# A change to a kernel

A Trainium2 kernel in raw Bass. Each change is traced through the code before it is run; then its result is given, and at the end why.

## The inputs

From the reference program:

~~~python
D_MODEL = 1024
BATCH = 1
SEQ = 512
DEPTH = 2
HEAD_DIM = 64
N_TOK_HEADS = 12
N_KV_HEADS = 3
GQA_GROUP = N_TOK_HEADS // N_KV_HEADS
N_MEM_HEADS = 4
N_MEM = 256
Q_W = N_TOK_HEADS * HEAD_DIM
KV_W = N_KV_HEADS * HEAD_DIM
QM_W = N_MEM_HEADS * HEAD_DIM
IN_W = Q_W + 2 * KV_W + QM_W
MIX_WIDTH = Q_W + QM_W
D_FF = -(-8 * D_MODEL // (3 * 256)) * 256
N_MIXERS = 3
BLOCK = 128
A_RADIUS = 128
C_GROUPS = ((128, 1), (512, 4), (2048, 16))
ROPE_THETA = 500000.0
ROPE_DIMS = HEAD_DIM // 4
AXIAL_THETA = 10000.0
GRID_W = 64
EPS = 1e-6
N_A = (DEPTH + 2) // N_MIXERS
N_B = (DEPTH + 1) // N_MIXERS
ATTN_SCALE = HEAD_DIM ** -0.5
DEPTH_2 = 1
RW_HEADS = 8
RW_HEAD_DIM = 64
RW_DIM = RW_HEADS * RW_HEAD_DIM
W_LORA = 64
A_LORA = 64
G_LORA = 128
GN_EPS = 64e-5
MLA_HEADS = 8
QK_NOPE = 64
QK_ROPE = 32
V_HEAD = 64
Q_LORA = 384
KV_LORA = 256
ROPE_THETA_2 = 10000.0
Q_BLOCK = 128
N_GROUPS = 4
EXPERTS_PER_GROUP = 8
N_EXPERTS = N_GROUPS * EXPERTS_PER_GROUP
TOP_K = 2
D_EXPERT = 256
def setup_inputs(seed=0):
    out = dict(first_inputs(seed))
    for name, value in second_inputs(seed + 1).items():
        if name != "x":
            out[name + "_2"] = value
    return out
def setup_inputs(seed=0):
    import zlib
    import numpy as np
    out = dict(_drawn_inputs(seed))
    spreads = {}
    factors = {'mem_norm_g': 2.865,
     'attn_sink': 8.0,
     'qk_norm_g': 7.762,
     'g_ffn_post': 2.87,
     'mix_norm_g_2': 5.446,
     'rw_w_up_2': 27.824,
     'rw_a0_2': 5.454,
     'rw_k_k_2': 24.824,
     'rw_k_a_2': 3.383,
     'rw_gn_w_2': 46.59,
     'rw_gn_b_2': 55.077,
     'mla_g_qa_2': 8.0,
     'mla_g_kva_2': 7.623,
     'ffn_norm_g_2': 14.521,
     'moe_b_group_2': 38.606,
     'moe_b_router_2': 44.701,
     'final_norm_g_2': 7.788}
    for name, (base, spread) in spreads.items():
        noise = np.random.default_rng([zlib.crc32(name.encode()), seed]).standard_normal(out[name].shape)
        drawn = base * np.exp(spread * noise) if base else spread * noise
        out[name] = __import__('jax').numpy.asarray(drawn.astype(out[name].dtype))
    for name, factor in factors.items():
        out[name] = (out[name] * factor).astype(out[name].dtype)
    return out
~~~

## The kernel

This version passes the check below. Parts that the changes do not touch are left out, as marked.

~~~python
from contextlib import ExitStack, nullcontext
import numpy as np
import concourse.bass as bass
from concourse import mybir
F32 = mybir.dt.float32
I32 = mybir.dt.int32
F32R = mybir.dt.float32r
U32 = mybir.dt.uint32
ALU = mybir.AluOpType
ACT = mybir.ActivationFunctionType
AX = mybir.AxisListType.X
P = 128
# ... lines 13 to 49 left out
    up = lambda n: (sc // (2 * n) == tc // (2 * n)) & (sc % (2 * n) < n) & (tc % (2 * n) >= n)
# ... lines 51 to 90 left out
    def up(self, *name):
        self.n += self.step
        self.at[name] = self.n
        self.by.last = (self.sem, self.n)
        return self.sem, self.step
# ... lines 96 to 98 left out
def build(nc, I, out, hn_scr, y_scr, x_scr, consts):
    with ExitStack() as ctx:
# ... lines 101 to 146 left out
        PB = PBf.rearrange("p (b h n) -> p b h n", b=2, h=4)
# ... lines 148 to 169 left out
        def bank(e, key, by, step, of=allb):
            b = of.ids[of.n % len(of.ids)]
            of.n += 1
            if freed[b] is not None:
                e.wait_ge(*freed[b][0][freed[b][1]])
            freed[b] = (by, step)
            key = key if isinstance(key, tuple) else (key,)
            assert key not in seat or not Mark.counting, key
            seat[key] = b
            return ps[b]
        held = lambda *key: ps[seat.get(key, 0) if Mark.counting else seat[key]]
# ... lines 181 to 186 left out
        def tr(e, o, i):
            n = i.shape[0]
            return e.transpose(o, i, ident[0:n, 0:n])
        def p_unread(e, n, of=allb):
            b = of.ids[of.n % len(of.ids)]
            if freed[b] is not None:
                e.wait_ge(*freed[b][0][freed[b][1]])
            for _ in range(n):
                mm(e, ps[b][:, 0:P], ident, ident, True, True)
# ... lines 196 to 248 left out
        def load(e, j):
# ... lines 250 to 257 left out
            for view, src in jobs[j]:
                e.dma_start(view(slot(j)), src).then_inc(*d_ring[j % 3].up(j))
# ... lines 260 to 270 left out
        NORMS = dict(
# ... lines 272 to 278 left out
        def a_norm_tile(e, tag, i):
            src, nt, D_, scr, g, dst = NORMS[tag]
            e.activation(scr(i), src(i), ACT.Square, scale=float(D_ ** -0.5), accum_out=NS[tag][0][:, i:i + 1]).then_inc(
# ... lines 282 to 285 left out
        def v_norm_scaled(e, tag, i):
            src, nt, D_, scr, g, dst = NORMS[tag]
# ... lines 288 to 291 left out
            e.tensor_scalar(scr(i), src(i), rs, None, ALU.mult).then_inc(*v_norm.up(tag, "h", i))
        def v_norm_turned(e, tag, i):
            src, nt, D_, scr, g, dst = NORMS[tag]
            for k0 in range(0, D_ // P, 4):
# ... lines 296 to 298 left out
                e.tensor_tensor(dst[:, k0:k0 + n, i * P:(i + 1) * P], iv, g[:, k0:k0 + n].unsqueeze(2).broadcast_to((P, n, P)),
# ... lines 300 to 309 left out
        def p_norm_tile(e, tag, i):
            src, nt, D_, scr, g, dst = NORMS[tag]
            e.wait_ge(*v_norm[tag, "h", i])
            for k0 in range(0, D_ // P, 4):
                n = min(4, D_ // P - k0)
                bk = bank(e, (tag, i, k0), v_norm, (tag, "out", i, k0))
                for k in range(n):
                    t = tr(e, bk[:, k * P:k * P + P], scr(i)[:, (k0 + k) * P:(k0 + k + 1) * P])
# ... lines 318 to 325 left out
        def a_split(e, hi, view, *name):
            e.wait_ge(*v_half[name])
            e.activation(view(hi[1]), view(hi[0]), ACT.Copy).then_inc(*a_half.up(*name))
# ... lines 329 to 356 left out
        def a_mkv_bank(e, l, i):
            e.wait_ge(*p_mkv["mkv", l, i])
            bk = held("mkv", l, i)
            e.activation(KM[:, i, :], bk[:, 0:256], ACT.Copy).then_inc(*a_mkv.up("km", l, i))
            e.activation(VM[:, i, :], bk[:, 256:512], ACT.Copy).then_inc(*a_mkv.up("vm", l, i))
# ... lines 362 to 374 left out
        def p_mkv_turn(e, l, i, hp):
            bk = bank(e, ("kms", l, i, hp), a_mkv, ("kms", l, i, hp))
            e.wait_ge(*v_mkv["split", l, i, hp])
            for x in range(4):
                t = tr(e, bk[:, x * P:(x + 1) * P], KMH[:, x * P:(x + 1) * P])
            t.then_inc(*p_mkv.up("kms", l, i, hp))
        def a_mkv_turn(e, l, i, hp):
            e.wait_ge(*p_mkv["kms", l, i, hp])
            e.activation(KMS[:, :, 2 * hp:2 * hp + 2, i * P:(i + 1) * P], held("kms", l, i, hp).rearrange(
                "p (v h q) -> p v h q", v=2, h=2), ACT.Copy).then_inc(*a_mkv.up("kms", l, i, hp))
# ... lines 385 to 434 left out
        def p_qkv_first(e):
# ... lines 436 to 450 left out
            tr(e, bank(e, "gains", v_norm, ("gains",))[:, 0:103], GR).then_inc(*p_norm.up("gains"))
# ... lines 452 to 553 left out
        def a_qkv_bank(e, l, i, c):
            c0, n = CHUNKS[c]
            e.wait_ge(*p_qkv["qkv", l, i, c])
            e.activation(QKV[:, i, c0:c0 + n], held("qkv", l, i, c)[:, 0:n], ACT.Copy).then_inc(*a_qkv.up("out", l, i, c))
# ... lines 558 to 617 left out
        def unit(l, g, i):
            u = dict(name=(l, g, i), b=i % 2, scale=SCALE, mask=None, sink=None)
            qs, gb = slice(i * P, (i + 1) * P), g % 2
            if l == 2:
                n = (i + 1) * P
                u.update(n=n, scale=float(MSCALE), mask=k_("causal")[:, 512 - n:512], pt=PTC, o=YMT[:, 2 * g:2 * g + 2, qs],
                         qk=lambda h: [(QTh[0:96, h, qs], KTh[0:96, h, 0:n])],
# ... lines 625 to 639 left out
        def order_of(l, g=None):
            return [(l, g_, i) for g_ in (range(4) if g is None else (g,)) for i in range(4)]
# ... lines 642 to 672 left out
        def a_exps(e, u, old):
# ... lines 674 to 678 left out
            for h in range(4):
                src = PB[:, b, h, 0:n] if u["mask"] is not None else held("s", u["name"], h)[:, 0:n]
                e.activation(PB[:, b, h, 0:n], src, ACT.Exp, bias=ngm[:, h:h + 1], scale=u["scale"],
# ... lines 682 to 692 left out
        def p_turns(e, u):
            e.wait_ge(*a_att["exp", u["name"], 3])
            for k in range(u["n"] // P):
                bk = bank(e, ("t", u["name"], k), v_att if on_vec(k) else a_att, ("pt", u["name"], k))
                for x, h in enumerate((0, 2, 1, 3)):
                    t = tr(e, bk[:, x * P:(x + 1) * P], PB[:, u["b"], h, k * P:(k + 1) * P])
# ... lines 699 to 707 left out
        def a_divisors(e, u, last):
# ... lines 709 to 711 left out
            e.activation(RDEN, held("r", u["name"])[:, 0:256], ACT.Copy).then_inc(*a_att.up("r", u["name"]))
        def turned(u, k):
            return p_att[("turned", u["name"]) if k == u["n"] // P - 1 else ("t", u["name"], k)]
        def a_turns(e, u, old):
            if old:
                e.wait_ge(*p_att["pv", old])
            for k in range(u["n"] // P):
                if not on_vec(k):
                    e.wait_ge(*turned(u, k))
                    e.activation(u["pt"][:, k, :], held("t", u["name"], k), ACT.Copy).then_inc(*a_att.up("pt", u["name"], k))
# ... lines 722 to 737 left out
            if u["own"]:
                for h in range(4):
                    r, m = h % 2, h // 2
                    for k in range(nk):
                        if h == 0:
                            e.wait_ge(*(v_att if on_vec(k) else a_att)["pt", u["name"], k])
                        t = mm(e, bk[64 * r:64 * r + 64, m * P:(m + 1) * P], u["pv"](h, k),
                               u["pt"][:, k, (2 * r + m) * P:(2 * r + m + 1) * P], k == 0, k == nk - 1)
            t.then_inc(*p_att.up("pv", u["name"]))
        def v_out(e, u):
            e.wait_ge(*p_att["pv", u["name"]])
            e.wait_ge(*a_att["r", u["name"]])
            two = lambda ap: ap[:, 0:256].rearrange("p (m q) -> p m q", m=2)
            e.tensor_tensor(u["o"], two(held("o", u["name"])), two(RDEN), ALU.mult).then_inc(*v_att.up("o", u["name"]))
        evac_q = lambda l, g, i: ("q", l, g, i)
        def p_prepare(e, l, g, i):
            hl = HL[i % 2]
            bk = bank(e, ("q", l, g, i), a_att, ("q", l, g, i))
            e.wait_ge(*v_att["ql", l, g, i])
            for h in range(4):
                t = tr(e, bk[:, h * P:(h + 1) * P], hl[:, h * P:(h + 1) * P])
            t.then_inc(*p_att.up("q", l, g, i))
            if g < 3:
                bk = bank(e, ("k", l, g, i), a_att, ("k", l, g, i))
                e.wait_ge(*v_att["kl", l, g, i])
                for v in range(2):
                    t = tr(e, bk[:, v * P:(v + 1) * P], hl[:, 512 + v * P:640 + v * P])
                t.then_inc(*p_att.up("k", l, g, i))
        def hl_before(l, g, i):
            if i >= 2:
                return p_att[("k" if g < 3 else "q"), l, g, i - 2]
            return p_att["k", l, g - 1, i + 2] if g else None
        def v_prepare(e, l, g, i):
            hl = HL[i % 2]
            c0 = 256 * g if g < 3 else 1152
            if g == 3:
                e.wait_ge(*moved(l, i, 2))
            q4 = QKV[:, i, c0:c0 + 256].rearrange("p (h d) -> p h d", h=4)
            o4 = hl[:, 0:512].rearrange("p (h v d) -> p h v d", h=4, v=2)
            if hl_before(l, g, i):
                e.wait_ge(*hl_before(l, g, i))
            e.tensor_scalar(o4[:, :, 0, :].bitcast(I32), q4.bitcast(I32), -4096, None, ALU.bitwise_and).then_inc(
                *v_att.up("qh", l, g, i))
            e.wait_ge(*vec.last)
            e.tensor_tensor(o4[:, :, 1, :], q4, o4[:, :, 0, :], ALU.subtract).then_inc(*v_att.up("ql", l, g, i))
            if g < 3:
                k2 = QKV[:, i, 768 + 64 * g:832 + 64 * g].unsqueeze(1).broadcast_to((P, 2, 64))
                kv = hl[:, 512:768].rearrange("p (v r d) -> p v r d", v=2, r=2)
                e.tensor_scalar(kv[:, 0].bitcast(I32), k2.bitcast(I32), -4096, None, ALU.bitwise_and).then_inc(
                    *v_att.up("kh", l, g, i))
                e.wait_ge(*vec.last)
                e.tensor_tensor(kv[:, 1], k2, kv[:, 0], ALU.subtract).then_inc(*v_att.up("kl", l, g, i))
        def a_prepare(e, l, g, i):
            gb = g % 2
            if g >= 2:
                e.wait_ge(*p_att["s", (l, g - 2, 3), 3])
            e.wait_ge(*p_att["q", l, g, i])
            e.activation(QST[:, gb, :, i * P:(i + 1) * P], held("q", l, g, i).rearrange("p (h q) -> p h q", h=4),
                         ACT.Copy).then_inc(*a_att.up("q", l, g, i))
            if g < 3:
                e.wait_ge(*p_att["k", l, g, i])
                e.activation(KST[:, gb, :, i * P:(i + 1) * P], held("k", l, g, i)[:, 0:256].rearrange(
                    "p (v q) -> p v q", v=2), ACT.Copy).then_inc(*a_att.up("k", l, g, i))
        def prepared_before(n):
            g = n // 4
            return [(g + 1, i) for i in ((0,), (1,) if g else (0, 1), (2, 3), ())[n % 4]] if g < 3 else []
        MEM_AT = {3: (1, 0), 6: (1, 1)}
        def made_ready(e, l, n, prepare, memory):
            for g, i in prepared_before(n):
                prepare(e, l, g, i)
            if n in MEM_AT:
                memory(e, l, *MEM_AT[n])
        def p_attention(e, l, names):
            us = [unit(*n) for n in names]
            for n in range(2):
# ... lines 813 to 818 stand in the diff
                slot_done[T16J[l]] = slot_done[MKV(l)]
                for i in range(NT):
                    e.wait_ge(*moved(l, i, 2))
            for n, u in enumerate(us):
                p_turns(e, u)
                p_divisors(e, u)
                if n + 2 < len(us):
                    if l < 2:
                        made_ready(e, l, n + 2, p_prepare, p_mkv_turn)
                        if (n + 2) % 4 == 0:
                            g = (n + 2) // 4
# ... lines 830 to 837 stand in the diff
            for n in range(ahead):
                v_maxima(e, us[n], None)
                if l < 2:
                    made_ready(e, l, n + 1, v_prepare, v_mkv_split)
            for n, u in enumerate(us):
                v_divide(e, u)
                if ahead == 1 and n + 1 < len(us):
# ... lines 845 to 850 stand in the diff
                if n + 3 < len(us) and l < 2:
                    made_ready(e, l, n + 3, v_prepare, v_mkv_split)
                beside(n)
            v_out(e, us[-1])
        def a_attention(e, l, names, beside=lambda n: None):
            us = [unit(*n) for n in names]
            a_exps(e, us[0], None)
            if l < 2:
                made_ready(e, l, 1, a_prepare, a_mkv_turn)
            for n, u in enumerate(us):
                if n + 1 < len(us):
                    a_exps(e, us[n + 1], before(names, n + 1, 2))
                if n == 0 and l < 2:
                    a_mkv_bank(e, l, 1)
                a_turns(e, u, before(names, n, 1 if l == 2 else 2))
# ... lines 866 to 871 stand in the diff
        OB = [place(f"OB{i}", U0 + 8192 + i * D, D) for i in range(NT)]
        XS = [place(f"XS{i}", U0 + 4096 + i * D, D) for i in range(NT)]
        JB, WT = place("JB", U0 + 12288, D), place("WT", U0 + 18432, D)
        ZH, ZL = both("ZH", U0 + 7168, 4096), both("ZL", U0 + 11264, 4096)
        POST = {}
        for l in range(2):
            POST["wo", l] = dict(o=lambda i: OB[i], junk=lambda i: JB, scr=lambda i: XS[i], g=gcol("g_ffn_pre", l),
                                 split=((T16f, T16r), (HTf, HTr)))
            POST["dn", l] = dict(o=lambda i: T16[:, i], junk=lambda i: T16[:, i], scr=lambda i: PB2 if i % 2 else WT,
                                 g=gcol("g_mix_pre", 1) if l == 0 else gcol("mix_norm_g_2"),
                                 split=(ZH, ZL) if l else None)
        def p_post_turn(e, tag, i, of=allb):
            scr = POST[tag]["scr"](i)
            for q in range(2):
                bk = bank(e, (tag, "T", i, q), v_post, (*tag, "out", i, q), of)
                e.wait_ge(*v_post[(*tag, "normed", i)])
                for k in range(4):
                    t = tr(e, bk[:, k * P:k * P + P], scr[:, (4 * q + k) * P:(4 * q + k + 1) * P])
                t.then_inc(*p_post.up(*tag, "T", i, q))
        def a_post_half(e, tag, h, i):
            junk = POST[tag]["junk"](i)
            e.wait_ge(*p_post[(*tag, "bank", h, i)])
            e.wait_ge(*act.last)
            e.activation(junk[:, 512 * h:512 * h + 512], held(*tag, h, i), ACT.Square, scale=1 / 32.0,
                         accum_out=MS_H[:, 4 * h + i:4 * h + i + 1]).then_inc(*a_post.up(*tag, "half", h, i))
        def v_post_half(e, tag, h, i):
            c = slice(512 * h, 512 * h + 512)
            e.wait_ge(*a_post[(*tag, "half", h, i)])
            e.tensor_tensor(POST[tag]["o"](i)[:, c], held(*tag, h, i), ROW[:, c], ALU.mult).then_inc(
                *v_post.up(*tag, "half", h, i))
        def v_post_out(e, tag, i, q):
            g = POST[tag]["g"]
            e.wait_ge(*p_post[(*tag, "T", i, q)])
            e.tensor_tensor(HT[:, 4 * q:4 * q + 4, i * P:(i + 1) * P], k4(held(tag, "T", i, q)),
                            g[:, 4 * q:4 * q + 4].unsqueeze(2).broadcast_to((P, 4, P)), ALU.mult).then_inc(
                *v_post.up(*tag, "out", i, q))
        tile_of = lambda i: lambda ap: k3(ap)[:, :, i * P:(i + 1) * P]
        def v_post_high(e, tag, i):
            hi, lo = POST[tag]["split"]
            e.tensor_scalar(tile_of(i)(hi[0]).bitcast(I32), tile_of(i)(HTf).bitcast(I32), -4096, None,
                            ALU.bitwise_and).then_inc(*v_half.up(*tag, i, "mask"))
        def v_post_low(e, tag, i):
            hi, lo = POST[tag]["split"]
            e.tensor_tensor(tile_of(i)(lo[1]), tile_of(i)(HTf), tile_of(i)(hi[0]), ALU.subtract).then_inc(
                *v_half.up(*tag, i))
        def v_post_step(e, tag, i, mean_beside=lambda: None, square_beside=lambda: None):
            z, c = POST[tag], slice(i, i + 1)
            late = tag == ("dn", 1)
            if i < NT:
                e.wait_ge(*vec.last)
                e.scalar_tensor_tensor(MS[:, c], MS_H[:, c], eps6, MS_H[:, 4 + i:5 + i], ALU.add, ALU.add).then_inc(
                    *v_post.up(*tag, "mean", i))
                mean_beside()
            if i and not (late and i == 3):
                v_post_out(e, tag, i - 1, 0)
            if i < NT:
                e.wait_ge(*g_pow[(*tag, i)])
                e.scalar_tensor_tensor(X[:, i], z["o"](i), RS[:, c], X[:, i], ALU.mult, ALU.add).then_inc(
                    *v_post.up(*tag, "sum", i))
            if late and i == 3:
                v_post_out(e, tag, i - 1, 0)
            if i:
                v_post_out(e, tag, i - 1, 1)
            if i < NT:
                square_beside()
                e.wait_ge(*a_post[(*tag, "x", i)])
                e.tensor_scalar(MS2[:, c], MS2[:, c], eps6, None, ALU.add).then_inc(*v_post.up(*tag, "mean2", i))
                e.wait_ge(*g_pow[(*tag, "x", i)])
                if i >= 2:
                    e.wait_ge(*p_post[(*tag, "T", i - 2, 1)])
                e.tensor_scalar(z["scr"](i), X[:, i], RS2[:, c], None, ALU.mult).then_inc(*v_post.up(*tag, "normed", i))
            if i and z["split"]:
                e.wait_ge(*vec.last)
                v_post_high(e, tag, i - 1)
                if not late:
# ... lines 947 to 955 left out
        def a_post_step(e, tag, i):
# ... lines 957 to 962 left out
            if i and z["split"]:
                hi = z["split"][0]
                for x in ((), (), (), range(NT))[i - 1] if tag == ("dn", 1) else (i - 1,):
                    e.wait_ge(*v_half[(*tag, x)])
                    e.activation(tile_of(x)(hi[1]), tile_of(x)(hi[0]), ACT.Copy).then_inc(*a_half.up(*tag, x))
# ... lines 968 to 1035 left out
        def a_o_high(e, l, i):
            e.wait_ge(*v_half["O", l, i])
            e.activation(tile_of(i)(T16r), tile_of(i)(T16f), ACT.Copy).then_inc(*a_half.up("O", l, i))
        def a_wo(e, l):
# ... lines 1040 to 1043 left out
            for k in range(4):
                e.wait_ge(*v_half["W", l, k])
                e.activation(WOH[l][k][1], WOH[l][k][0], ACT.Copy).then_inc(*a_half.up("W", l, k))
# ... lines 1047 to 1286 left out
        def a_columns(e):
            first = a_rows(e, 0)
            seen = 0
            for s4, (c0, nc_) in enumerate(ZC):
                for q in range(nc_):
# ... lines 1292 to 1300 left out
                    e.activation(ZI[:, c % 2, 1:513], held("z", c), ACT.Copy).then_inc(*a_z.up("zi", c))
# ... lines 1302 to 1349 left out
        def p_by_token(e, name, src, sel, by, step):
            bk = bank(e, name, by, step, sideb)
            for m in range(4):
                t = mm(e, bk[:, 2 * m:2 * m + 2], src[:, m * P:(m + 1) * P], SEL[sel], True, True)
            t.then_inc(*p_rw.up(*name))
        def p_to_rows(e, name, src, by, step):
            bk = bank(e, name, by, step, sideb)
            for m in range(4):
                t = mm(e, bk[:, m * P:(m + 1) * P], src[:, m * P:(m + 1) * P], ident, True, True)
            t.then_inc(*p_rw.up(*name))
        def p_rows(e, j):
            D_ = SETS[j % 2]
# ... lines 1362 to 1372 left out
            if j == 0:
                p_unread(e, 10, sideb)
# ... lines 1375 to 1381 left out
        def a_rows(e, j):
# ... lines 1383 to 1390 left out
            e.activation(T5, k0_, ACT.Copy, scale=gcol("rw_k_k_2")[:, js]).then_inc(*a_rw.up("kk1", j))
# ... lines 1392 to 1504 left out
        def p_front(e, j):
# ... lines 1506 to 1508 left out
            if j == 0:
                p_unread(e, 6, mainb)
# ... lines 1511 to 1529 left out
            for x, src in enumerate((lambda m: v_[:, m * P:(m + 1) * P], lambda m: KH[:, m * P:(m + 1) * P],
                                     lambda m: BH[:, m * P:(m + 1) * P], lambda m: ARt[:, m, 0:128])):
                bk = bank(e, ("T", j, x), a_rw, ("T", j, x), mainb)
                for m in range(4):
                    t = tr(e, bk[:, m * P:(m + 1) * P], src(m))
# ... lines 1535 to 1546 left out
        def a_front(e, j):
# ... lines 1548 to 1550 left out
            for x, dst in enumerate((VT[j % 2], Kt, Bt)):
                e.wait_ge(*p_rw["T", j, x])
                e.activation(dst, v4(held("T", j, x)), ACT.Copy).then_inc(*a_rw.up("T", j, x))
# ... lines 1554 to 1556 left out
            e.activation(AU.rearrange("p (h m) n -> p m h n", h=2)[:, :, :, 0:64], halves_of(held("T", j, 3)), ACT.Copy).then_inc(
# ... lines 1558 to 1560 left out
            e.activation(AU[:, :, 64:128], i8(held("us", j)), ACT.Copy).then_inc(*a_rw.up("us", j))
# ... lines 1562 to 1590 left out
        def p_middle(e, j):
            GM, Vt = GMS[j % 2], VT[j % 2]
            if j == 0:
                p_unread(e, 8, mainb)
# ... lines 1595 to 1667 left out
        def a_middle(e, j):
            for lv in range(5):
                for q in range(2):
                    e.wait_ge(*p_rw["t1", j, lv, q])
                    e.activation(T1b[:, 4 * q:4 * q + 4, :], held("t1", j, lv, q)[:, 0:256].rearrange("p (i n) -> p i n", i=4),
                                 ACT.Copy).then_inc(*a_rw.up("t1", j, lv, q))
# ... lines 1674 to 1676 left out
            for q in range(2):
                e.wait_ge(*p_rw["pp", j, q])
                e.activation(PP[:, 4 * q:4 * q + 4, :], v4(held("pp", j, q)), ACT.Copy).then_inc(*a_rw.up("pp", j, q))
# ... lines 1680 to 1713 left out
        def p_cq_first(e, of):
            loaded(e, CQJ)
            w = slot_w(384)(slot(CQJ))
            bk = bank(e, ("cq", 0), a_la, ("cq", 0), of)
            for k in range(8):
                t = mm(e, bk[:, 0:384], HT[:, k, 0:P], w[:, k, :], k == 0, k == 7)
                if k == 7:
                    t.then_inc(*p_la.up("cq", 0))
# ... lines 1722 to 1779 left out
                if lv >= 2:
                    e.wait_ge(*p_rw["t1", j, lv - 2, 1])
                elif j:
                    e.wait_ge(*p_rw["t1", j - 1, 4 if lv == 0 else 3, 1])
                e.tensor_tensor(LM[x], GM[:, :, 0:64], k_(f"up{n}").unsqueeze(1).broadcast_to((P, 8, 64)),
                                ALU.mult).then_inc(*g_rw.up("lm", j, lv))
        def together(main, other):
            for _ in main:
                next(other, None)
            for _ in other:
                pass
        def recurrence(e, front, middle, scan, group_norm, rows):
            for _ in front(e, 0):
                pass
            for j in range(4):
                def side(j=j):
                    if j:
                        yield from group_norm(e, j - 1)
                    if j < 3:
                        yield from rows(e, j + 1)
                together(middle(e, j), side())
                together(scan(e, j), front(e, j + 1) if j < 3 else iter(()))
        p_la, v_la, a_la = mark("la_bank", pe), mark("la_step", vec), mark("la_moved", act)
        KF = at("KF", 3200, 3072).rearrange("p (i h d) -> p i h d", i=4, h=8)
        YMT = k3(at("YMT", 6272, 2048))
        QS = at("QS", 8832, 3072).rearrange("p (i h d) -> p i h d", i=4, h=8)
        QTh, KTh = [at(n, c, 2048).rearrange("p (h t) -> p h t", h=4) for n, c in (("QTh", 11904), ("KTh", 13952))]
        VV = at("VV", 22016, 2048).rearrange("p (i h d) -> p i h d", i=4, h=8)
        TMP = at("TMP", 26112, 512)
        GX = both("GX", 0, 4096)
        YR = Z[:, 0:4, :]
        posf = small(4)
        ang, nn, cosm, sinm = [TMP[:, 64 * q:64 * q + 64] for q in range(4)]
        a3 = lambda ap: ap.rearrange("p (i c) -> p i c", i=4)
        even = lambda n: a_la if n % 2 == 0 else v_la
        def v_angles(e):
            ni = TMP[:, 256:320].bitcast(I32)
            def step(name="step"):
                e.wait_ge(*vec.last)
                return v_la.up(name)
            e.wait_ge(*d_small["all"])
            e.wait_ge(*a_rw["e0", 3])
            mk = step()
            e.tensor_copy(posf, posi.bitcast(I32)).then_inc(*mk)
            yield
            mk = step()
            e.tensor_tensor(a3(ang), posf.unsqueeze(2).broadcast_to((P, 4, 16)), k_("invf").unsqueeze(1).broadcast_to((P, 4, 16)),
                            ALU.mult).then_inc(*mk)
            yield
            mk = step()
            e.tensor_scalar(nn, ang, float(1 / (2 * np.pi)), None, ALU.mult).then_inc(*mk)
            yield
            mk = step()
            e.tensor_copy(ni, nn).then_inc(*mk)
            yield
            mk = step()
            e.tensor_copy(nn, ni).then_inc(*mk)
            yield
            c1 = 6.28125
            c2 = float(np.float32(np.round((2 * np.pi - c1) * 2 ** 20) / 2 ** 20))
            c3 = float(2 * np.pi - c1 - c2)
            for c_ in (c1, c2, c3):
                mk = step()
                e.scalar_tensor_tensor(ang, nn, -c_, ang, ALU.mult, ALU.add).then_inc(*mk)
                yield
            pi_ = 3.1415925
            mk = step()
            e.tensor_scalar(ang, ang, pi_, -pi_, ALU.min, ALU.max).then_inc(*mk)
            yield
            mk = step()
            e.tensor_scalar(nn, ang, -1.0, None, ALU.mult).then_inc(*mk)
            yield
            mk = step()
            e.tensor_tensor(nn, nn, ang, ALU.max).then_inc(*mk)
            yield
# ... lines 1855 to 1860 stand in the diff
                w = slot_w(n)(slot(j_))
                for i in range(NT):
                    if (name, i) != ("cq", 0):
                        bk = bank(e, (name, i), even(i), (name, i))
                        for k in range(8):
                            t = mm(e, bk[:, 0:n], HT[:, k, i * P:(i + 1) * P], w[:, k, :], k == 0, k == 7)
                        t.then_inc(*p_la.up(name, i))
                    next(other, None)
                    next(other, None)
                    if name == "ck" and i:
                        p_norm_tile(e, "qd", i - 1)
                slot_done[j_] = (p_la, (name, 3))
            p_norm_tile(e, "qd", 3)
            loaded(e, QUJ)
            w = slot_w(768, 0, 3)(slot(QUJ))
            for i in range(NT):
                e.wait_ge(*v_norm["qd", "out", i, 0])
                for h in range(2):
                    bk = bank(e, ("qu", i, h), even(h), ("qu", i, h))
                    for k in range(3):
                        t = mm(e, bk[:, 0:384], QDT[:, k, i * P:(i + 1) * P], w[:, k, 384 * h:384 * h + 384], k == 0, k == 2)
                    t.then_inc(*p_la.up("qu", i, h))
                p_norm_tile(e, "kd", i)
            slot_done[QUJ] = (p_la, ("qu", 3, 1))
            loaded(e, KVJ)
            w = slot_w(1024, 0, 2)(slot(KVJ))
            for i in range(NT):
                e.wait_ge(*v_norm["kd", "out", i, 0])
                for h in range(2):
                    bk = bank(e, ("kv", i, h), a_la, ("v", i, h))
                    for k in range(2):
# ... lines 1892 to 1912 stand in the diff
            e.activation(cosm, nn, ACT.Sin).then_inc(*a_la.up("cos"))
            for name, dst, n in (("cq", CQ, 384), ("ck", CK, 288)):
                for i in range(NT):
                    if i % 2 == 0:
                        e.wait_ge(*p_la[name, i])
                        e.activation(dst[:, i, :], held(name, i)[:, 0:n], ACT.Copy).then_inc(*a_la.up(name, i))
                    next(other, None)
                    next(other, None)
                    if name == "ck":
                        e.wait_ge(*even(i)["cq", i])
                        a_norm_tile(e, "qd", i)
            for i in range(NT):
                e.wait_ge(*even(i)["ck", i])
                a_norm_tile(e, "kd", i)
            for i in range(NT):
                e.wait_ge(*p_la["qu", i, 0])
                e.activation(QS[:, i, 0:4, :], held("qu", i, 0)[:, 0:384].rearrange("p (h d) -> p h d", h=4),
                             ACT.Copy).then_inc(*a_la.up("qu", i, 0))
            for i in range(NT):
                for h in range(2):
                    e.wait_ge(*p_la["kv", i, h])
                    b4 = held("kv", i, h).rearrange("p (h d) -> p h d", h=4)
                    e.activation(KF[:, i, 4 * h:4 * h + 4, 0:64], b4[:, :, 0:64], ACT.Copy).then_inc(*a_la.up("k", i, h))
# ... lines 1936 to 1948 stand in the diff
                    if i % 2:
                        e.wait_ge(*p_la[name, i])
                        e.tensor_copy(dst[:, i, :], held(name, i)[:, 0:n]).then_inc(*v_la.up(name, i))
                    next(other, None)
                    next(other, None)
                    if name == "ck":
                        v_norm_scaled(e, "qd", i)
                        if i:
                            v_norm_turned(e, "qd", i - 1)
            cb = lambda ap, h: a3(ap).unsqueeze(2).broadcast_to((P, 4, h, 16))
            qv = lambda ap: ap.rearrange("p (i h c) -> p i h c", i=4, h=8)
            v_norm_turned(e, "qd", 3)
            v_norm_scaled(e, "kd", 0)
            e.wait_ge(*a_la["cos"])
            for i in (0, 2):
                e.wait_ge(*a_la["ck", i])
            v_rotate(e, v_la, CK[:, :, 256:272], CK[:, :, 272:288], CK[:, :, 256:272], CK[:, :, 272:288],
                     a3(cosm), a3(sinm), a3(TMP[:, 320:384]), a3(TMP[:, 384:448]), "rope", "k")
            e.wait_ge(*vec.last)
            e.tensor_copy(KF[:, :, :, 64:96], CK[:, :, 256:288].unsqueeze(2).broadcast_to((P, 4, 8, 32))).then_inc(*v_la.up("kf"))
            for i in range(NT):
                v_norm_turned(e, "kd", i)
                if i < 3:
                    v_norm_scaled(e, "kd", i + 1)
                e.wait_ge(*p_la["qu", i, 1])
                e.tensor_copy(QS[:, i, 4:8, :], held("qu", i, 1)[:, 0:384].rearrange("p (h d) -> p h d", h=4)).then_inc(
                    *v_la.up("qu", i, 1))
            e.wait_ge(*a_la["qu", 3, 0])
            v_rotate(e, v_la, QS[:, :, :, 64:80], QS[:, :, :, 80:96], QS[:, :, :, 64:80], QS[:, :, :, 80:96],
                     cb(cosm, 8), cb(sinm, 8), qv(HL[1][:, 0:512]), qv(HL[0][:, 0:512]), "rope", "q")
# ... lines 1979 to 1990 stand in the diff
        MT = k3(ML[0])
        HN = [at("HN0", 25600, 1024), PB2, at("HN2", 24576, 1024), at("HN3", 12928, 1024)]
        ms_n, rs_n = small(4), small(4)
        YLO = (both("YRL", U0, 2048), both("YML", U0 + 6272, 2048))
        YHI = [[both(f"YH{br}{k}", c, 512) for k, c in enumerate(cs)] for br, cs in enumerate((
            (U0 + 26624, U0 + 27136, U0 + 27648, U0 + 8320), (U0 + 26112, U0 + 24576, U0 + 25088, U0 + 25600)))]
        whole = lambda ap: ap
        def y_low(br, k):
            return tuple(a[:, 512 * k:512 * k + 512] for a in YLO[br])
        def b_low(q, a=0, n=2048):
            return tuple(s[:, a:a + n] for s in SL[BRJ(q) % 3])
        def v_y_half(e, br, k):
            e.wait_ge(*vec.last)
            v_split(e, YHI[br][k], y_low(br, k), whole, "y", br, k)
        def a_y_half(e, br, k):
            a_split(e, YHI[br][k], whole, "y", br, k)
        def v_b_half(e, q, a):
            loaded(e, BRJ(q))
            v_split(e, b_low(q, 2048 + 1024 * a, 1024), b_low(q, 1024 * a, 1024), whole, "b", q, a)
        def a_b_half(e, q, a):
            a_split(e, b_low(q, 2048 + 1024 * a, 1024), whole, "b", q, a)
        def v_ahead(e, n):
            if n < 4:
                v_y_half(e, 0, n)
            elif n < 6:
                v_b_half(e, 0, n - 4)
            elif n == 6:
                v_y_half(e, 1, 0)
        def a_ahead(e, n):
            if n < 4:
                a_y_half(e, 0, n)
            elif n < 6:
                a_b_half(e, 0, n - 4)
            elif n == 6:
                a_y_half(e, 1, 0)
        def p_branches(e):
            hh = (k3(GX[1]), k3(HTr))
            for q in range(4):
                for br in range(2):
                    e.wait_ge(*a_half["b", q, br])
                    wb = [slot_w(256, 0, 4)(b_low(q, 1024 * (br + x), 1024)[1]) for x in (2, 0)]
                    for c in range(2):
                        bk = bank(e, ("br", q, c, br), v_ga, ("gated", q, c, br))
                        for k in range(4):
                            if q == 0 and c == 0:
                                e.wait_ge(*a_half["y", br, k])
                            t = mm3(e, bk, [w[:, k, c * P:(c + 1) * P] for w in wb], (YHI[br][k][1], y_low(br, k)[1]),
                                    k == 0, k == 3)
                        t.then_inc(*p_ga.up("br", q, c, br))
                slot_done[BRJ(q)] = (p_ga, ("br", q, 1, 1))
                e.wait_ge(*a_half["w", GTJ(q), 3072])
                if q == 0:
                    e.wait_ge(*a_half["gx", 3])
                wv = halves(GTJ(q))
                for c in range(2):
                    for br in range(2):
                        bk = bank(e, ("ga", q, c, br), a_ga, ("tanh", q, c, br))
                        for k in range(8):
                            o_ = br * 2048 + k * 256 + c * P
                            t = mm3(e, bk, [a[:, o_:o_ + P] for a in wv], [a[:, k, :] for a in hh], k == 0, k == 7)
                        t.then_inc(*p_ga.up("ga", q, c, br))
                slot_done[GTJ(q)] = (p_ga, ("ga", q, 1, 1))
        def a_branches(e):
            for k in range(1, 4):
                a_y_half(e, 1, k)
            a_take(e, GTJ(0), 4096)
            for q in range(4):
                if q < 3:
                    for a in range(2):
                        a_b_half(e, q + 1, a)
                a_take(e, GTJ(q + 1) if q < 3 else OUTJ(0), 4096)
                for c in range(2):
                    for br in range(2):
                        e.wait_ge(*p_ga["ga", q, c, br])
                        if q:
# ... lines 2066 to 2095 left out
        def p_hn_turn(e, i):
            for q in range(2):
                bk = bank(e, ("hn", i, q), v_ou, ("h", i, q))
                e.wait_ge(*v_ou["hn", i])
                for k in range(4):
                    t = tr(e, bk[:, k * P:k * P + P], HN[i][:, (4 * q + k) * P:(4 * q + k + 1) * P])
# ... lines 2102 to 2109 left out
        def p_out(e):
# ... lines 2111 to 2129 left out
            p_unread(e, 10)
# ... lines 2131 to 2237 left out
        def p_router(e):
            p_unread(e, 13)
# ... lines 2240 to 2246 left out
            p_unread(e, 8)
            p_places(e, "idx", 0, 16, "unused")
            p_unread(e, 20)
# ... lines 2250 to 2493 left out
        def p_expert_x(e, n):
            xg = XG[par(n)]
            for hf in range(2):
                bk = bank(e, ("xT", n, hf), v_mo, ("xT", n, hf), of_block(n))
                e.wait_ge(*d_gat[par(n)][n])
                for k in range(4):
                    t = tr(e, bk[:, k * P:(k + 1) * P], xg.rearrange("p (q k) -> p k q", k=8)[:, 4 * hf + k, :])
# ... lines 2501 to 2529 left out
        def a_last_places(e, x):
            e.wait_ge(*p_fin["places", x])
            for q in range(2):
                e.activation(WL[x][q], held("places", x)[:, 256 * q:256 * q + 256].rearrange("p (i t) -> p i t", i=2),
                             ACT.Copy).then_inc(*a_fin.up("places", x, q))
# ... lines 2535 to 2574 left out
        def p_expert_down(e, n):
            a, aT = ACTB[n % 2], AT_[n % 2]
            if n == LAST - 1:
                p_unread(e, 8)
# ... lines 2579 to 2583 left out
            for k in range(2):
                t = tr(e, bk[:, k * P:(k + 1) * P], a.rearrange("p (q k) -> p k q", k=2)[:, k, :])
# ... lines 2586 to 2596 left out
        def a_expert_down(e, n):
            e.wait_ge(*p_mo["aT", n])
            e.activation(AT_[n % 2], held("aT", n)[:, 0:256].rearrange("p (k t) -> p k t", k=2), ACT.Copy).then_inc(
                *a_mo.up("aT", n))
            if n == LAST:
                e.wait_ge(*p_mo["y", n])
                e.activation(YL[0], held("y", n, 0), ACT.Copy).then_inc(*a_mo.up("y", n, 0))
                e.wait_ge(*p_mo["down", n])
                e.activation(YL[1], held("y", n, 1), ACT.Copy).then_inc(*a_mo.up("y", n, 1))
# ... lines 2606 to 2609 left out
            e.activation(YB[par(n)][:, 0:512], held("y", n, 0), ACT.Copy).then_inc(*a_mo.up("y", n, 0))
# ... lines 2611 to 2736 left out
        def sync(e):
# ... lines 2738 to 2748 left out
            for dst, v in rows[:2]:
                e.dma_start(dst, v).then_inc(*d_first.up("gains"))
# ... lines 2751 to 2756 left out
            for dst, v in rows[2:]:
                e.dma_start(dst, v).then_inc(*d_gain.up("all"))
# ... lines 2759 to 2768 left out
            def row(src, *name):
                e.dma_start(ROW, src.partition_broadcast(P)).then_inc(*d_row.up(*name))
# ... lines 2771 to 2792 left out
        def tensor(e):
            e.wait_ge(*d_first["gains"])
            tr(e, bank(e, "gc", v_norm, ("gc",))[:, 0:16], GR[0:16]).then_inc(*p_norm.up("gc"))
            for l in range(2):
                p_qkv_second(e) if l else p_qkv_first(e)
                e.wait_ge(*a_att["k", l, 0, 3])
                p_attention(e, l, order_of(l))
# ... lines 2800 to 2811 left out
        def vector(e):
# ... lines 2813 to 2815 left out
            for l in range(2):
# ... lines 2817 to 2820 left out
                v_attention(e, l, order_of(l))
# ... lines 2822 to 2831 left out
        def scalar(e):
# ... lines 2833 to 2838 left out
            for l in range(2):
# ... lines 2840 to 2843 left out
                a_attention(e, l, order_of(l))
# ... lines 2845 to 2921 left out
~~~

## The check

Each version is built for the chip and then run in the instruction-level simulator with its race detector on. The run must end, and the outputs must be finite and agree with the reference within bounds. A version can fail by a data race, a semaphore race, a deadlock, NaN or inf, wrong values, a read of memory that it has not written, or a refusal by the build. The simulator fills memory that was never written with NaN and refuses most reads of bytes that still belong to an earlier tile. The race detector takes semaphore waits and drains, with what follows from them, as order. Queue order serves between TensorE's matmuls and transposes, except in the row-tile case below; on another engine it does not order a compute instruction's write after an earlier compute instruction's read, whatever the distance. It also counts as data races, when nothing orders them, two engines on one PSUM bank and 32-partition quadrant, reads included; two matmuls from different row tiles of one tiling mode into one bank and quadrant; and two Pool instructions in which different Q7 cores both read or both write the same 16 partitions, the cores being counted from each operand's start partition. A wait on an engine's compute instruction covers its earlier compute instructions. Most reads of SBUF or PSUM bytes last written under another tensor's name are refused, padding included.

## Change 1, to the kernel above

~~~diff
--- before.py
+++ after.py
@@ -813,6 +813,9 @@
                 if n and l < 2:
                     p_unread(e, 8 - l)
                     made_ready(e, l, n, p_prepare, p_mkv_turn)
+                if l == 2 and n == 0:
+                    e.wait_ge(*a_la["hT", 0, 1, 2])
+                    e.wait_ge(*v_la["hT", 0, 1, 3])
                 p_scores(e, us[n])
             if l < 2:
                 p_mkv_bank(e, l, 1)
@@ -830,8 +833,14 @@
                             e.wait_ge(*a_att["k" if g < 3 else "q", l, g, 3])
                             if g == 3:
                                 e.wait_ge(*a_mkv["kms", l, 1, 1])
+                    if l == 2 and n == 2:
+                        e.wait_ge(*a_la["hT", 1, 1, 2])
+                        e.wait_ge(*v_la["hT", 1, 1, 3])
                     p_scores(e, us[n + 2])
                 p_values(e, u)
+                if l == 2 and n == 1:
+                    p_heads_turned(e, 1, 0)
+                    p_heads_turned(e, 1, 1)
         def v_attention(e, l, names, beside=lambda n: None):
             us = [unit(*n) for n in names]
             ahead = 1 if l == 2 else 2
@@ -845,6 +854,8 @@
                     v_maxima(e, us[n + 1], before(names, n + 1, 2))
                 if n:
                     v_out(e, us[n - 1])
+                if l == 2 and n == 2:
+                    v_heads_turned(e, 1)
                 v_turns(e, u, before(names, n, 1 if l == 2 else 2))
                 if ahead == 2 and n + 2 < len(us):
                     v_maxima(e, us[n + 2], before(names, n + 2, 2))
@@ -866,6 +877,8 @@
                 a_divisors(e, u, before(names, n, 1))
                 if n + 2 < len(us) and l < 2:
                     made_ready(e, l, n + 2, a_prepare, a_mkv_turn)
+                if l == 2 and n == 1:
+                    a_heads_turned(e, 1)
                 beside(n)
         p_post, v_post, a_post = mark("post_bank", pe), mark("post_step", vec), mark("post_squared", act)
         MS_H, MS, RS, MS2, RS2 = small(8), small(4), small(4), small(4), small(4)
@@ -1855,6 +1868,25 @@
             mk = step("ang")
             e.tensor_scalar(nn, nn, -1.0, float(np.pi / 2), ALU.mult, ALU.add).then_inc(*mk)
             yield
+        def p_heads_turned(e, g, s):
+            for h in range(4):
+                bk = bank(e, ("hT", g, s, h), even(h), ("hT", g, s, h))
+                e.wait_ge(*v_la["rope", "q"])
+                if g == 0 and s:
+                    e.wait_ge(*a_la["v", 3, 1])
+                for i in range(4):
+                    t = tr(e, bk[0:96, i * P:(i + 1) * P], (QS, KF)[s][:, i, 4 * g + h, :])
+                t.then_inc(*p_la.up("hT", g, s, h))
+        def a_heads_turned(e, g):
+            for s, dst in ((0, QTh), (1, KTh)):
+                for h in (0, 2):
+                    e.wait_ge(*p_la["hT", g, s, h])
+                    e.activation(dst[0:96, h, :], held("hT", g, s, h)[0:96, :], ACT.Copy).then_inc(*a_la.up("hT", g, s, h))
+        def v_heads_turned(e, g):
+            for s, dst in ((0, QTh), (1, KTh)):
+                for h in (1, 3):
+                    e.wait_ge(*p_la["hT", g, s, h])
+                    e.tensor_copy(dst[0:96, h, :], held("hT", g, s, h)[0:96, :]).then_inc(*v_la.up("hT", g, s, h))
         def p_latent(e, other):
             for name, j_, n, x in (("cq", CQJ, 384, 0), ("ck", CKJ, 288, 0)):
                 loaded(e, j_)
@@ -1892,21 +1924,10 @@
                         t = mm(e, bk, KDT[:, k, i * P:(i + 1) * P], w[:, k, 512 * h:512 * h + 512], k == 0, k == 1)
                     t.then_inc(*p_la.up("kv", i, h))
             slot_done[KVJ] = (p_la, ("kv", 3, 1))
-            for g in range(2):
-                for s, src in ((0, QS), (1, KF)):
-                    for h in range(4):
-                        bk = bank(e, ("hT", g, s, h), even(h), ("hT", g, s, h))
-                        e.wait_ge(*v_la["rope", "q"])
-                        if g == 0 and s:
-                            e.wait_ge(*a_la["v", 3, 1])
-                        for i in range(4):
-                            t = tr(e, bk[0:96, i * P:(i + 1) * P], src[:, i, 4 * g + h, :])
-                        t.then_inc(*p_la.up("hT", g, s, h))
-                if g == 0:
-                    p_unread(e, 12)
-                e.wait_ge(*a_la["hT", g, 1, 2])
-                e.wait_ge(*v_la["hT", g, 1, 3])
-                p_attention(e, 2, order_of(2, g))
+            p_heads_turned(e, 0, 0)
+            p_heads_turned(e, 0, 1)
+            p_unread(e, 12)
+            p_attention(e, 2, order_of(2, 0) + order_of(2, 1))
         def a_latent(e, other):
             e.wait_ge(*v_la["ang"])
             e.activation(sinm, ang, ACT.Sin).then_inc(*a_la.up("sin"))
@@ -1936,13 +1957,8 @@
                     e.activation(VV[:, i, 4 * h:4 * h + 4, :], b4[:, :, 64:128], ACT.Copy).then_inc(*a_la.up("v", i, h))
             for q in range(4):
                 a_split(e, GX, chunk(1024 * q), "gx", q)
-            for g in range(2):
-                for s, dst in ((0, QTh), (1, KTh)):
-                    for h in (0, 2):
-                        e.wait_ge(*p_la["hT", g, s, h])
-                        e.activation(dst[0:96, h, :], held("hT", g, s, h)[0:96, :], ACT.Copy).then_inc(
-                            *a_la.up("hT", g, s, h))
-                a_attention(e, 2, order_of(2, g), lambda n, g=g: a_ahead(e, 4 * g + n))
+            a_heads_turned(e, 0)
+            a_attention(e, 2, order_of(2, 0) + order_of(2, 1), lambda n: a_ahead(e, n))
         def v_latent(e, other):
             for name, dst, n in (("cq", CQ, 384), ("ck", CK, 288)):
                 for i in range(NT):
@@ -1979,12 +1995,8 @@
             e.wait_ge(*p_la["ck", 3])
             for q in range(4):
                 v_split(e, GX, (HTf, HTr), chunk(1024 * q), "gx", q)
-            for g in range(2):
-                for s, dst in ((0, QTh), (1, KTh)):
-                    for h in (1, 3):
-                        e.wait_ge(*p_la["hT", g, s, h])
-                        e.tensor_copy(dst[0:96, h, :], held("hT", g, s, h)[0:96, :]).then_inc(*v_la.up("hT", g, s, h))
-                v_attention(e, 2, order_of(2, g), lambda n, g=g: v_ahead(e, 4 * g + n))
+            v_heads_turned(e, 0)
+            v_attention(e, 2, order_of(2, 0) + order_of(2, 1), lambda n: v_ahead(e, n))
         p_ga, v_ga, a_ga = mark("branch_bank", pe), mark("branch_step", vec), mark("branch_tanh", act)
         SG = at("SG", 12928, 2048).rearrange("p (b t) -> p b t", b=4)
         MH, ML = both("MH", U0 + 2048, 4096), both("ML", U0 + 8832, 4096)
~~~

### Trace

**Step 1. The diff, hunk by hunk.**
- `p_attention`, opening loop: for `l == 2, n == 0`, waits on `a_la["hT",0,1,2]` and `v_la["hT",0,1,3]`.
- `p_attention`, main loop: at `n == 2`, the same waits for group 1 before `p_scores(us[4])`; at the end of `n == 1`, `p_heads_turned(e,1,0)` and `(e,1,1)`, taking eight PSUM banks from `allb`.
- `v_attention`: at `n == 2`, `v_heads_turned(e,1)` between `v_out` and `v_turns`; it writes QTh/KTh heads 1, 3.
- `a_attention`: at `n == 1`, `a_heads_turned(e,1)` after `a_divisors`; it writes QTh/KTh heads 0, 2.
- Three new helpers with the old bodies.
- `p_latent`, `a_latent`, `v_latent`: two four-unit calls become one eight-unit call; `beside` receives n = 0..7 directly.

**Step 2. Do the helpers keep the old instructions?** `p_heads_turned` has the same bank key, `even(h)` release, `rope` wait and `v,3,1` wait. `(QS, KF)[s]` equals the old `src`. The names are closures defined before any call. For group 1 the `v,3,1` wait is absent as before; PE already passed it in group 0. QS and KF are now read earlier than before, with their last writers already waited for through `rope q` and `v,3,1`. All operands are the old ones on the same engines. Nothing changes here.

**Step 3. Unit numbering.** The names are (2,0,0..3),(2,1,0..3), so n = 0..7 and `b = i % 2` gives 0,1,0,1,0,1,0,1. PB parity therefore still alternates across the seam: unit 4 has b = 0, two after unit 2. `before(names, 4, 1)` and `before(names, 4, 2)` should now give units 3 and 2 (its body is left out), so PTC and PB gain explicit predecessor waits where the second call formerly passed an empty start. `a_turns` shows the use: `e.wait_ge(*p_att["pv", old])`.

**Step 4. QTh and KTh are single-buffered: can group 1 overwrite what group 0 still reads?** `unit` reads `QTh[0:96, h, qs]` and `KTh[0:96, h, 0:n]`, with no group index. Readers are `p_scores` of units 0 to 3. PE order: scores 0, 1; n=0 issues scores 2; n=1 issues turns 1, divisors 1, scores 3, values 1, then hT group 1. Both writers wait on `p_la["hT", 1, s, h]`, an increment of a PE transpose issued after scores 3. The check says a wait on an engine's compute instruction covers its earlier compute instructions, and the Trainium skill, on TensorE, says matmuls complete in program order. The overwrite is ordered after the last old read.

**Step 5. The first new read.** Scores 4 is issued by PE at n=2, after `e.wait_ge(*a_la["hT", 1, 1, 2])` and `e.wait_ge(*v_la["hT", 1, 1, 3])`. ACT increments (0,0),(0,2),(1,0),(1,2); Vector (0,1),(0,3),(1,1),(1,3). These are the last of each list, so all eight copies are covered. Group 0's equivalent waits sit before scores 0. The removed waits thus both reappear.

**Step 6. Do the eight banks for hT close a cycle?** With eight banks in rotation, the eight uses before hT are those of PE trip n=1: t(1,0), t(1,1), r(1), s(3,0..3), o(1). So hT(0,0), hT(0,1) follow t(1,·); hT(0,2) follows r(1); hT(0,3), hT(1,0), hT(1,1), hT(1,2) follow s(3,0..3); hT(1,3) follows o(1).
- t(1,·) is released by `pt` copies: ACT's in `a_turns(1)`, before `a_heads_turned`; Vector's in trip 1.
- r(1): `a_divisors(1)`, just before `a_heads_turned`.
- o(1): `v_out(1)` at Vector trip 2, before `v_heads_turned`.
- s(3,·): the release is in `p_scores`, left out. `a_exps` has `src = PB[...] if u["mask"] is not None else held("s", ...)`; units of l = 2 have a mask, so ACT does not read these banks and the reader is Vector, in `v_maxima`. `v_maxima(3)` is at Vector trip 2, before `v_heads_turned`.

If the release were instead ACT's exp of unit 3, ACT would block: `a_exps(3)` comes at trip 2, behind `a_heads_turned`. The printed lines point to Vector as reader, so that stays a residual risk.

**Step 7. Does Vector reach `v_maxima(3)` while ACT is parked in `a_heads_turned`?** Vector trip 1: divide 1, maxima 2, out 0, turns 1, beside 1. Trip 2: divide 2, maxima 3. Divide 2 needs `exp` of unit 2, which ACT issues first in its trip 1, before parking. Maxima 3 needs scores 3 (PE trip 1, before hT) and unit 1's turns or values, also before hT. `beside(1)` is `v_y_half(e,0,1)`, waiting on `vec.last` and the body of `v_split`, which is left out; the printed ACT partner `a_split` waits on Vector, not the other way. Then out 1 needs `pv` 1 (PE, before hT) and `r` 1 (ACT, before parking). Vector reaches its hT waits, PE issues all eight, ACT is released. No cycle appears.

**Step 8. The banks after hT.** PE trip 2 takes t(2,0..2), r(2), s(4,0..3): exactly hT(0,0..3) and hT(1,0..3). The releases are `a_la`/`v_la` copies. Vector's copies precede `v_turns(2)` and ACT's precede `a_exps(3)` and `a_turns(2)`, so neither side waits for a PE result that these bank waits hold back. `p_turns(2)` needs only exp of unit 2. Scores 4 then lets `v_maxima(4)` run at Vector trip 3.

**Step 9. The last trips.** n=5 issues scores 7; n=6 and n=7 issue none. n=7 ends with values 7, and `v_out(us[-1])` closes Vector. Group 0's last `v_out(3)` moves from the end of a call to trip 4. `beside(6)` is `v_y_half(e,1,0)`, reading YMT row k=0, written by group 0 outputs of units 0..3. All four `v_out` are issued by trip 4, and `e.wait_ge(*vec.last)` orders the read. The rows k=1..3 are not read there.

**Step 10. `p_unread(e, 12)`.** It still follows the group 0 transposes. It waits on the next bank's release and does not advance `of.n`, so the next user, scores 0, takes that bank after the same release. PE order serves between these writes.

**Step 11. Semaphores.** Every mark is still incremented by one engine; moving the `a_la`, `v_la`, `p_la` increments only changes the issue order against other marks. Keys ("hT", g, s, h) are made once each, so the `seat` assertion holds. `l < 2` calls take none of the new branches.

**Step 12. Weighing.** The hazards met first would be the QTh overwrite (closed by the `p_la["hT",...]` waits behind scores 3) and the eight-bank cycle (closed by placing `v_heads_turned` after maxima 3 and out 1). The riskiest new access is ACT's write of QTh at trip 1, closed by `e.wait_ge(*p_la["hT", g, s, h])`. What remains is the unseen release of the score banks, which would give a deadlock if it were ACT's. The forecast is a pass.

Verdict before the run: it passes the check (chance of passing: 84 in 100).

### Result

The version passed the check.

## Why change 1 passed

A near version deadlocked:

~~~text
DeadlockException: Deadlock detected!
simulate(): machine quiescent with 12 timeline(s) still parked — deadlock:
  Core 0: PE waits for DVE, DVE waits for PE.
  The program has branches, so an instruction said to be still to come may never run.
  Core 0: PE is stuck at I-10207 (EventSemaphore, just before kernel.py:189): att_step (Sem130) is 429 and must be >= 430. DVE I-15878 (TensorTensor, kernel.py:751) would add 1, but comes 2 instructions after I-15875, where DVE is stuck; 38 more instructions would add to it.
[cut]
~~~

From that version to this one:

~~~diff
--- before.py
+++ after.py
@@ -853,8 +853,8 @@
                 if ahead == 1 and n + 1 < len(us):
                     v_maxima(e, us[n + 1], before(names, n + 1, 2))
+                if n:
+                    v_out(e, us[n - 1])
                 if l == 2 and n == 2:
                     v_heads_turned(e, 1)
-                if n:
-                    v_out(e, us[n - 1])
                 v_turns(e, u, before(names, n, 1 if l == 2 else 2))
                 if ahead == 2 and n + 2 < len(us):
~~~

It holds because Vector finishes `v_out` of unit 1 before it waits for group 1's turned heads. The fragile place is PE's trip n = 1, which ends with `p_heads_turned(e, 1, 0)` and `(e, 1, 1)`. These take eight banks, each only after its previous user is released.

That trip's earlier bank uses are two `t` banks (unit 1 has n = 256), one `r`, four `s` and one `o`: eight uses. So, if the rotation has eight banks, the last turn, `("hT", 1, 1, 3)`, gets the bank of `o` of unit 1. `v_out` releases it by incrementing `v_att` as "o".

In the passing code `v_out(e, us[n - 1])` at n = 2 stands before `v_heads_turned(e, 1)`. The near version swaps them, and the message shows the cycle. PE is stuck just before a transpose because `att_step` is 429 and must be >= 430. The increment that would serve is a TensorTensor on DVE, from its line the multiply in `v_out`, which comes after I-15875, where DVE is stuck. DVE's own wait is not printed; likely it is `e.wait_ge(*p_la["hT", g, s, h])`.

The rule is in the code: `bank` waits for the release of a bank's last use, and an engine does not pass an unmet wait.

On a chip. No chip run of this version is shown, and a pass in the simulator leaves that open.

The trace in hindsight. Step 6 decided it: it placed hT(1,3) after o(1) and closed that with "`v_out(1)` at Vector trip 2, before `v_heads_turned`". The near version breaks exactly that order and deadlocks, so the closing line is the real one. Recounted: 2 + 1 + 4 + 1 = 8 banks in trip 1, and 3 + 1 + 4 = 8 for the uses after hT in step 8.

Step 6 assumed eight banks in `allb` and a Vector release of the score banks; `p_scores`, `p_divisors`, `v_maxima` and the head of `p_values` are left out. Steps 3, 7 and 9 also lean on unprinted bodies (`before`, `v_split`). With eight banks, a release of the score banks by ACT's exp of unit 3 would have deadlocked, as step 6 says, so the pass rules that release out; the line that names the release is still not printed.

To carry over. When PE work that takes rotating PSUM banks moves into an attention pipeline, count back to each bank's last use and check that the engine releasing it does so before it waits for the new PE result.
